# A change to a kernel

A Trainium2 kernel in raw Bass for eight cores. Each change is traced through the code before it is run; then its result is given, and at the end why.

## The inputs

From the reference program:

~~~python
D_MODEL = 1024
BATCH = 8
SEQ = 2048
DEPTH = 1
DEC_BATCH = 128
DEC_SEQ = 8
PAST_LEN = 16384
MIX_WIDTH = D_MODEL
RET_WIDTH = MIX_WIDTH // 2
RET_HEADS = 4
RET_HD = RET_WIDTH // RET_HEADS
CONV_WIDTH = MIX_WIDTH - RET_WIDTH
CONV_K = 3
RET_CHUNK = 128
ROPE_BASE = 10000.0
D_FF = ((8 * D_MODEL + 3 * 256 - 1) // (3 * 256)) * 256
IN_COLS = 4 * RET_WIDTH + 3 * CONV_WIDTH
NORM_EPS = 1e-6
GN_EPS = 1e-5
def setup_inputs(seed: int = 0) -> dict:
    key = jax.random.key(seed)
    ks = jax.random.split(key, 16)
    f32 = jnp.float32
    nrm = lambda k, s, sc: jax.random.normal(k, s, f32) * sc
    return {
        "x_prompt": nrm(ks[0], (BATCH, SEQ, D_MODEL), 1.0),
        "x_sample": nrm(ks[1], (DEC_BATCH, DEC_SEQ, D_MODEL), 1.0),
        "state_conv": nrm(ks[2], (DEPTH, DEC_BATCH, CONV_K - 1, CONV_WIDTH), 1.0),
        "state_ret": nrm(ks[3], (DEPTH, DEC_BATCH, RET_HEADS, RET_HD, RET_HD), 0.5),
        "norm1_g": 1.0 + nrm(ks[4], (DEPTH, D_MODEL), 0.01),
        "w_in": nrm(ks[5], (DEPTH, D_MODEL, IN_COLS), D_MODEL ** -0.5),
        "conv_w": nrm(ks[6], (DEPTH, CONV_K, CONV_WIDTH), 0.5),
        "ret_gn_g": 1.0 + nrm(ks[7], (DEPTH, RET_WIDTH), 0.01),
        "w_out": nrm(ks[8], (DEPTH, MIX_WIDTH, D_MODEL), MIX_WIDTH ** -0.5),
        "norm2_g": 1.0 + nrm(ks[9], (DEPTH, D_MODEL), 0.01),
        "w_gate": nrm(ks[10], (DEPTH, D_MODEL, D_FF), D_MODEL ** -0.5),
        "w_up": nrm(ks[11], (DEPTH, D_MODEL, D_FF), D_MODEL ** -0.5),
        "w_down": nrm(ks[12], (DEPTH, D_FF, D_MODEL), D_FF ** -0.5),
        "norm_f_g": 1.0 + nrm(ks[13], (D_MODEL,), 0.01),
    }
~~~

## The kernel

This version passes the check below. Parts that the changes do not touch are left out, as marked.

~~~python
import numpy as np
from contextlib import ExitStack
import concourse.bass as bass
import concourse.mybir as mybir
from concourse.bass_utils import run_bass_kernel_spmd
F32 = mybir.dt.float32
BF16 = mybir.dt.bfloat16
AF = mybir.ActivationFunctionType
ALU = mybir.AluOpType
D = 1024
SEQ = 2048
NCORES = 8
DEC_PER = 16
DEC_SEQ = 8
PAST_LEN = 16384
H = 4
HD = 128
CW = 512
DFF = 2816
NFC = 22
INC = 3584
NT = 17
SMP = 16
EPS = 1e-6
GN_EPS = 1e-5
NGU = 11
HB = DEC_PER // 2
HALF_POS = SEQ // 2
SOON = 4
LATER = 10
NFA = 8
NFB = NFC - NFA
MIX = [[0, 1, 2, 3], [4, 5, 6, 7], [8, 9, 10, 11], [12, 13, 14, 15], [SMP]]
FFN = [[0, 1, 2, 3], [4, 5, 6, 7], [8, 9, 10], [11, 12, 13], [14, 15, SMP]]
PASSES = FFN + FFN
CLOSING = FFN[-1][-1]
IN_FFN = "FDEUITA"
BQ, BK, BV, BG, BB, BC, BX = range(7)
CONV_BLK = (BC, BX, BB)
LOAD_ORDER = (BQ, BK, BV, BG, BC, BX, BB)
FIRST = ("K0 Y0 K0 X0 Y0 X0 K0 Y0 K0 P0 X0 P0 X0 P0 Y0 Q0 K0 P0 K0 X4 Q0 Y4 Q0*2 K0 P4 Q0 K0 Q0 Q4 Q0 Q4 Q0 R0.00 K0 Q0 "
         "R0.01 Q0 P1 R0.02 Q4 Q0*2 R0.03 R0.10 G4 Y1 X1 C0 Z4 G0 R0.11 P1 C0 G0 X1 G0*2 R0.12 R0.20 C0 R0.04 R0.13 C0*2 "
         "R0.14 P1 Y1 R0.21 C0 R0.22 R0.30 X1 C0 Y1 C0 R0.31 C0*3 R0.23 R0.32 R0.24 X1 C0 P1 R0.33 Y1 ")
MIDDLE = ("Qn Xm Qn {0} Qn {1} Pm {0} {2} Qn J4 Gn Rn.00 Gn Ym Rn.01 {2} Ym Gn {2} Xm Qn Bo Rn.02 Qn No Bo Rn.03 Bo Gn S4 "
# ... lines 45 to 47 left out
LAST = ("G3 Q3*2 G3 Q3 R3.00 Q3 A1 S4*2 L0 G3 Q3 A0 G3 R3.01 B2 S4 R3.02 Q3 B2 N2 R3.03 M2 B2*2 R3.10 N2 Q3 M2 R3.11 Q3 "
         "V4 Q3 R3.12 B2*2 H2 R3.04 H2 B2 N2 M2 R3.13 Q3 H2 R3.20 B2 Q3 R3.14 B4 N2 C3 L0 R3.21 Q3 C3*2 A2 M2 R3.22 L0 C3 "
         "R3.30 C3 B4 R3.23 L0 R3.31 C3 R3.24 C3 R3.32 N4 C3 H2 C3 R3.33 C3 R3.34 C3 M4 H4 C3 ")
DRAIN = ("F0 W0 F0*2 B3 V3 B3 F0 B3 F0 B3 F0 M3 N3 M3 F0 N3 F0 W0 H3 N3 B3 F0 A3 H3 B3 M3 F0 H3 F0*2 N3 B3*2 F0*3 H3 M3 F0 ")
FIRST_PASS = ("F1*4 A4 F1*2 I0*4 F1*2 L0 F1*8 L0 D0*8 T0*4 F2*2 L0 F2*4 I1*4 F2*6 L0 F2*4 D1*8 L0 T1*4 F3*6 I2*3 F3*4 L0 F3*6 "
# ... lines 53 to 78 left out
WORK = _work()
def qstep(g, k):
    if g == 4:
        return k, 0
    return (k // 4, k % 4) if g == 0 else (k % 3, k // 3)
def cstep(g, k):
    if g == 4:
        return None, k
    if g == 0:
        return k % 4, k // 4
    return k // 3, k % 3
def dstep(g, k):
    return (k % 4, k // 4) if g == 0 else (k // 2, k % 2)
def ffn_range(g):
    return (0, NFA) if g < 5 else (NFA, NFC)
def _count():
    bank, tp, so, oo, xo, no, ro, eo, fo, io = {}, {}, {}, {}, {}, {}, {}, {}, {}, {}
    def b(key):
        bank[key] = len(bank)
    for st, g, k in WORK:
        T = PASSES[g] if st in IN_FFN else MIX[g]
# ... lines 100 to 156 left out
BANK, TP, SO, OO, XO, NO, RO, EO, FO, IO = _count()
BY_F = sorted(FO, key=FO.get)
IO_A = [sum(k < len(T) for T in FFN) for k in range(4)]
BY_ON = sorted(OO, key=OO.get)
BY_X = sorted(XO, key=XO.get)
BY_N = sorted(NO, key=NO.get)
def _const_tables():
    half = HD // 2
# ... lines 165 to 170 left out
    for t in range(NT):
# ... lines 172 to 174 left out
        else:
            pos = (PAST_LEN + (p % DEC_SEQ)).astype(np.float32)
            power = (p % DEC_SEQ) + 1.0 - DEC_SEQ
        ang = (pos[:, None] * inv[None, :]).astype(np.float32).astype(np.float64)
        cs[:, t, 0, :] = np.cos(ang)
        cs[:, t, 1, :] = np.sin(ang)
        sig[:, t, :] = gam[None, :] ** (-power[:, None]) * (HD ** -0.5)
        geps[:, t, :] = GN_EPS * gam[None, :] ** (-2.0 * power[:, None])
    j = p[:, None]
    i = p[None, :]
    mask_p = (j <= i).astype(np.float32)
    mask_s = ((j <= i) & (j // DEC_SEQ == i // DEC_SEQ)).astype(np.float32)
    m1 = (p[:, None] // DEC_SEQ == np.arange(DEC_PER)[None, :]).astype(np.float32)
    return cs, sig, geps, mask_p, mask_s, m1, gam ** float(SEQ - HALF_POS), gam ** float(DEC_SEQ)
def build_program():
    _, _, _, _, _, _, g_end, g_smp = _const_tables()
    nc = bass.Bass("TRN2", target_bir_lowering=False)
    def din(name, shape, dt=F32):
        return nc.dram_tensor(name, list(shape), dt, kind="ExternalInput").ap()
    def dout(name, shape, dt=F32):
        return nc.dram_tensor(name, list(shape), dt, kind="ExternalOutput").ap()
    def dtmp(name, shape, dt):
        return nc.dram_tensor(name, list(shape), dt, kind="Internal").ap()
# ... lines 198 to 206 left out
    g2b_d = din("g2b", [128, D])
    gfb_d = din("gfb", [128, D])
    gngT_d = din("gngT", [128, 4])
    cwT_d = din("cwT", [128, 4, 3])
# ... lines 211 to 216 left out
    ident_d = din("ident", [128, 128])
    y_d = dout("y", [NT * 128, D])
    convp_d = dout("convp", [2, CW])
    retp_d = dout("retp", [H, HD, HD])
# ... lines 221 to 224 left out
    with ExitStack() as st:
        def sb(stack, name, shape, dt=F32):
            return stack.enter_context(nc.sbuf_tensor(name, [128] + list(shape), dt))
        def sem(name):
            return st.enter_context(nc.semaphore(name))
        xr = [sb(st, "xr%d" % i, [D]) for i in range(2)]
        junk = sb(st, "junk", [D], BF16)
        identf = sb(st, "identf", [128])
# ... lines 233 to 235 left out
        ms = sb(st, "ms", [3 * NT])
        rstd = sb(st, "rstd", [3 * NT])
        with ExitStack() as mix:
            order = (BG, BQ, BK, BV, BC, BX, BB)
# ... lines 240 to 268 left out
            ST = sb(mix, "ST", [H, 128], BF16)
# ... lines 270 to 279 left out
            gvar = sb(mix, "gvar", [H])
            grstd = sb(mix, "grstd", [H])
            gnmr = sb(mix, "gnmr", [H])
            m1c = sb(mix, "m1c", [DEC_PER])
            halo = sb(mix, "halo", [4, 2])
            convT = sb(mix, "convT", [4, 32])
            sc_tok = xTs
            convs_o = Ccps
            convp_o = u[:, 0:512].rearrange("p (c n) -> p c n", c=4)
            Tst = ra[0][:, :].rearrange("p (h v) -> p h v", h=H)
        ffn = st.enter_context(ExitStack())
        gu = [sb(ffn, "gu%d" % i, [8, 2, 256], BF16) for i in range(4)]
        wdnA = sb(ffn, "wdnA", [NFA, D], BF16)
        gu += [sb(ffn, "gu%d" % i, [8, 2, 256], BF16) for i in (4, 5, 6)]
        h2T = sb(ffn, "h2T", [NT, 8, 128], BF16)
        sgg = [sb(ffn, "sgg%d" % i, [512], BF16) for i in range(2)]
        xr += [sb(ffn, "xr%d" % i, [D]) for i in (2, 3)]
        aT = sb(ffn, "aT", [2 * NFA, 512], BF16)
        gu += [sb(ffn, "gu%d" % i, [8, 2, 256], BF16) for i in (7, 8, 9, 10)]
        wdnB = sb(ffn, "wdnB", [NFB, D], BF16)
        gfb = sb(ffn, "gfb_sb", [D])
        banks = [st.enter_context(nc.psum_tensor("pb%d" % i, [128, 512], F32)) for i in range(4)]
        pS = st.enter_context(nc.psum_tensor("pS", [128, 4, 128], F32))
        pO = st.enter_context(nc.psum_tensor("pO", [128, 4, 128], F32))
        pI = st.enter_context(nc.psum_tensor("pI", [128, 4, 128], F32))
        pT = st.enter_context(nc.psum_tensor("pT", [128, 8, 128], BF16))
        id_in, g1_in, g2_in, gf_in, const_in = sem("id_in"), sem("g1_in"), sem("g2_in"), sem("gf_in"), sem("const_in")
        w_in_in = [sem("w_in_in%d" % i) for i in range(7)]
        w_out_in = sem("w_out_in")
        gu_in = [sem("gu_in%d" % j) for j in range(NGU)]
        wdn_in = [sem("wdn_in%d" % i) for i in range(4)]
        xin_in = [sem("xin_in%d" % i) for i in range(2)]
        x_first = [sem("x_first%d" % i) for i in range(3)]
        xr_in = [sem("xr_in%d" % i) for i in range(2)]
        xb_in = [sem("xb_in%d" % i) for i in range(4)]
        cs_in = [sem("cs_in%d" % i) for i in range(3)]
        decay_in = sem("decay_in")
        rf_in = [sem("rf_in%d" % i) for i in range(2)]
        h2T_in = [sem("h2T_in%d" % i) for i in range(5)]
        sc_in, h1_in = sem("sc_in"), sem("h1_in")
        g1_full, g1_done = sem("g1_full"), sem("g1_done")
        x2_out = [sem("x2_out%d" % i) for i in range(2)]
        rf_out = [sem("rf_out%d" % i) for i in range(2)]
        y_out = [sem("y_out%d" % i) for i in range(4)]
        xs_out = [sem("xs_out%d" % i) for i in range(4)]
        h2_out = [sem("h2_out%d" % i) for i in range(2)]
        cvp_out, cvs_out, rp_out = sem("cvp_out"), sem("cvs_out"), sem("rp_out")
        bank_full = [sem("bank_full%d" % i) for i in range(4)]
        pt_full, s_full, o_full, i_full = sem("pt_full"), sem("s_full"), sem("o_full"), sem("i_full")
        bank_free = [sem("bank_free%d" % i) for i in range(4)]
        pt_free, s_free, o_free = sem("pt_free"), sem("s_free"), sem("o_free")
        sq_done = [sem("sqx_done"), sem("sqh_done"), sem("sqy_done")]
        rbf_done, warm = sem("rbf_done"), sem("warm")
        identb_done, hb0_done, hb3_done, y_done = sem("identb_done"), sem("hb0_done"), sem("hb3_done"), sem("y_done")
        ag_done, convT_done, own = sem("ag_done"), sem("convT_done"), sem("dve_own")
        qk_done, vblk_done, gn_done, pool_own = sem("qk_done"), sem("vblk_done"), sem("gn_done"), sem("pool_own")
        rs_done = [sem("rsx_done"), sem("rsh_done"), sem("rsy_done")]
        block = st.enter_context(nc.Block())
        def filled(e, key):
            n = BANK[key]
            e.wait_ge(bank_full[n % 4], n // 4 + 1)
            return banks[n % 4]
        def drained(e, key):
            n = BANK[key]
            e.wait_ge(bank_free[n % 4], n // 4 + 1)
        def free_sem(key):
            return bank_free[BANK[key] % 4]
        def turned(e, key):
            e.wait_ge(pt_full, TP[key] + 1)
        def turned_out(e, key):
            e.wait_ge(pt_free, TP[key] + 1)
        def h1(g):
            return h1s if g == 4 else h1T[g % 2]
        def slot(t):
            return 4 if t == SMP else t % 4
        def cols(t):
            return slice(0, 128) if t == SMP else slice(128 * (t % 4), 128 * (t % 4) + 128)
        def before(seq, t):
            i = seq.index(t)
            return seq[i - 1] if i else None
        def x_buf(i):
            if 2 <= i < 5:
                return (xr[0][:, :], xr[1][:, :], Rf[0][:, :, :].rearrange("p b v -> p (b v)"))[i - 2], x_first[i - 2], 16
            n = i if i < 2 else i - 3
            return xin[n % 2][:, :], xin_in[n % 2], 16 * (n // 2 + 1)
        def h2_stored(e, n):
            for i in range(2):
                e.wait_ge(h2_out[i], 16 * ((n + 2 - i) // 2))
        def a_slot(g, fc):
            return NFA * (g % 2) + fc if g < 5 else fc % (2 * NFA)
        def h1_in_place(e, t):
            if ("x", t) in TP:
                turned_out(e, ("x", t))
            else:
                e.wait_ge(h1_in, 16 * (XO[t] - 4))
        def last_conv(g):
            return ("c", 4, None, 2) if g == 4 else ("c", g, 3, 2)
        def tensor_program(pe):
            def bank_for(key):
                n = BANK[key]
                if n >= 4:
                    pe.wait_ge(bank_free[n % 4], n // 4)
                return banks[n % 4], bank_full[n % 4]
            def dense(key, chunks, N):
                bk, done = bank_for(key)
                for i, (lhsT, rhs) in enumerate(chunks):
                    ins = pe.matmul(bk[:, 0:N], lhsT=lhsT, rhs=rhs, start=(i == 0), stop=(i == len(chunks) - 1))
                ins.then_inc(done, 1)
            def dense4(key, w):
                bk, done = bank_for(key)
                for c in range(4):
                    for kc in range(8):
                        ins = pe.matmul(bk[:, c * 128:(c + 1) * 128], lhsT=w[:, kc, c * 128:(c + 1) * 128],
                                        rhs=h1s[:, kc, :], start=(kc == 0), stop=(kc == 7))
                ins.then_inc(done, 1)
            def turn(key, count, src):
                n = TP[key]
                if n:
                    pe.wait_ge(pt_free, n)
                for a in range(count):
                    ins = pe.transpose(out=pT[:, a, :], in_=src(a), identity=identb[:, :])
                ins.then_inc(pt_full, 1)
# ... lines 402 to 407 left out
            for stage, g, k in WORK:
                T = PASSES[g] if stage in IN_FFN else MIX[g]
                N = 128 * len(T)
# ... lines 411 to 450 left out
                elif stage == "R":
# ... lines 452 to 463 left out
                    elif r == 2:
                        pe.wait_ge(s_free, SO[t] + 1)
                        drained(pe, ("q", t, BV))
                        if OO[t]:
                            pe.wait_ge(o_free, OO[t])
# ... lines 469 to 484 left out
                elif stage == "S":
# ... lines 486 to 507 left out
                    elif k == 10:
                        pe.wait_ge(s_free, SO[SMP] + 1)
                        drained(pe, ("xt", 7))
                        pe.wait_ge(o_free, OO[SMP])
                        for h in range(4):
# ... lines 513 to 519 left out
                elif stage == "B":
# ... lines 521 to 524 left out
                    turned_out(pe, ("on", t))
                    drained(pe, last_conv(g))
                    dense(("o", t, half), [(src[:, kc, cols(t)], w_out[half][:, kc, :]) for kc in range(8)], 512)
                elif stage == "F":
# ... lines 529 to 536 left out
                elif stage == "D":
# ... lines 538 to 543 left out
                    for fc in range(f0, f1):
                        if k == 0 and fc in (f0, f1 - 2, f1 - 1):
                            drained(pe, ("f", g, max(fc, f1 - 3), 1))
                        ins = pe.matmul(bk[:, :], lhsT=aT[:, a_slot(g, fc), s * 128:(s + 1) * 128],
                                        rhs=wd[:, fc - f0, half * 512:(half + 1) * 512], start=(fc == f0), stop=(fc == f1 - 1))
                    ins.then_inc(done, 1)
        def scalar_program(act):
            prior = []
            def square(kind, n, col, src):
                if prior:
                    act.wait_ge(*prior.pop())
                prior.append((sq_done[kind], n + 1))
                c = kind * NT + col
                act.activation(out=junk[:, :], in_=src, func=AF.Square, scale=1.0 / 32.0,
                               accum_out=ss[:, c:c + 1]).then_inc(sq_done[kind], 1)
            act.wait_ge(pool_own, 1)
            act.activation(out=junk[:, 0:4], in_=mhalf[:, :], func=AF.Silu).then_inc(warm, 1)
            prior.append((warm, 1))
            def normed(t):
                act.wait_ge(gn_done, OO[t] + 1)
                prior_tile = before(BY_ON, t)
                if prior_tile is not None:
                    turned(act, ("on", prior_tile))
                for h in range(4):
                    ins = act.activation(out=on[:, h * 128:(h + 1) * 128], in_=pO[:, h, :], func=AF.Identity,
                                         scale=grstd[:, h:h + 1], bias=gnmr[:, h:h + 1])
                ins.then_inc(o_free, 1)
            for stage, g, k in WORK:
                T = PASSES[g] if stage in IN_FFN else MIX[g]
                N = 128 * len(T)
# ... lines 574 to 606 left out
                elif stage == "C":
                    cc, i = cstep(g, k)
                    if i == 0:
                        bk = filled(act, ("c", g, cc, 0))
                        if 0 < g < 4:
                            drained(act, ("c", g - 1, cc, 2))
                        dst = Ccps[:, :, :] if g == 4 else Ccp[cc][:, :]
                        act.activation(out=dst, in_=bk[:, :], func=AF.Copy).then_inc(free_sem(("c", g, cc, 0)), 1)
# ... lines 615 to 643 left out
                elif stage == "N":
                    t = T[k]
                    drained(act, ("o", t, 1))
                    square(1, NO[t], t, xr[NO[t] % 2][:, :])
                elif stage == "M":
                    t = T[k]
                    drained(act, ("o", t, 1))
                    act.dma_start(out=x2_s[t], in_=xr[NO[t] % 2][:, :]).then_inc(x2_out[NO[t] % 2], 16)
                elif stage == "H":
                    t = T[k]
                    act.wait_ge(hb3_done, NO[t] + 1)
                    act.dma_start(out=h2_s[t], in_=hb3[NO[t] % 2][:, :]).then_inc(h2_out[NO[t] % 2], 16)
                elif stage == "F" and k % 2 == 0:
# ... lines 657 to 659 left out
                    if n >= 2:
                        drained(act, ("f",) + BY_F[n - 2] + (1,))
                    act.activation(out=sgg[n % 2][:, 0:N], in_=bk[:, 0:N], func=AF.Silu).then_inc(free_sem(("f", g, fc, 0)), 1)
                elif stage == "E":
                    t = T[k]
                    drained(act, ("d", g, k, 0))
                    if t == CLOSING:
                        act.wait_ge(*prior.pop())
                        for half in range(2):
                            drained(act, ("d", g, k, half))
                            part = slice(half * 512, (half + 1) * 512)
                            c = 2 * NT + t if half == 0 else 3 * NT
                            act.activation(out=junk[:, part], in_=xr[k][:, part], func=AF.Square, scale=1.0 / 32.0,
                                           accum_out=ss[:, c:c + 1]).then_inc(sq_done[2], 1)
                    else:
                        drained(act, ("d", g, k, 1))
                        square(2, EO[t], t, xr[k][:, :])
        def vector_program(dve):
            owned = [0]
            def mark(ins):
                owned[0] += 1
                ins.then_inc(own, 1)
            def settle():
                dve.wait_ge(own, owned[0])
# ... lines 684 to 697 left out
            def gated(t, dst, gate):
                turned(dve, ("on", t))
                if 4 <= t < SMP:
                    filled(dve, ("o", t - 4, 1))
                for h in range(4):
                    ins = dve.scalar_tensor_tensor(out=dst[:, h, cols(t)], in0=pT[:, h, :], scalar=gngT[:, h:h + 1],
                                                   in1=gate[:, h, cols(t)], op0=ALU.mult, op1=ALU.mult)
                ins.then_inc(pt_free, 1)
            def taps(out, src, cc, L):
                mark(dve.tensor_scalar(out=out, in0=src(2), scalar1=cwT[:, cc, 2:3], scalar2=None, op0=ALU.mult))
                for j in (1, 0):
                    settle()
                    mark(dve.scalar_tensor_tensor(out=out, in0=src(j), scalar=cwT[:, cc, j:j + 1], in1=out,
                                                  op0=ALU.mult, op1=ALU.add))
            dve.wait_ge(id_in, 16)
            dve.tensor_copy(out=identb[:, :], in_=identf[:, :]).then_inc(identb_done, 1)
            dve.wait_ge(g1_done, 2)
            for stage, g, k in WORK:
                T = PASSES[g] if stage in IN_FFN else MIX[g]
                N = 128 * len(T)
                if stage == "Y":
                    t = T[k]
                    i = XO[t]
                    dve.wait_ge(rs_done[0], i + 1)
                    if 0 < i < 6:
                        turned(dve, ("x", BY_X[i - 1]))
                    elif i:
                        h1_in_place(dve, BY_X[i - 1])
                    dve.scalar_tensor_tensor(out=hb0[:, :], in0=x_buf(i)[0], scalar=rstd[:, t:t + 1], in1=g1b[:, :],
                                             op0=ALU.mult, op1=ALU.mult).then_inc(hb0_done, 1)
                elif stage == "Z":
                    bk = filled(dve, "z")
                    dve.wait_ge(const_in, 80)
                    dve.tensor_copy(out=us[:, :, 0:2], in_=bk[:, 0:128].rearrange("p (b j) -> p b j", j=2)
                                    ).then_inc(free_sem("z"), 1)
                    drained(dve, "z")
                elif stage == "Q":
                    blk, s = qstep(g, k)
                    t = T[s]
                    if blk != BV:
# ... lines 738 to 745 left out
                        dve.tensor_tensor(out=ra[i % 2][:, :].rearrange("p (h t d) -> p h t d", h=4, t=2), in0=ps4, in1=cos,
                                          op=ALU.mult)
                        dve.tensor_tensor(out=rm[i % 2][:, :].rearrange("p (h t d) -> p h t d", h=4, t=2),
                                          in0=ps4[:, :, ::-1, :], in1=sin, op=ALU.mult).then_inc(free_sem(("q", t, blk)), 1)
                elif stage == "C" and g == 4:
                    cc, i = cstep(g, k)
                    u3 = us[:, :, :].rearrange("p (c b) l -> p c b l", c=4)
                    if i == 1:
                        drained(dve, ("c", 4, None, 0))
                        bk = filled(dve, ("c", 4, None, 1))
                        dve.tensor_tensor(out=us[:, :, 2:10], in0=bk[:, :].rearrange("p (b l) -> p b l", l=DEC_SEQ),
                                          in1=Ccps[:, :, :].rearrange("p c (b l) -> p (c b) l", l=DEC_SEQ),
                                          op=ALU.mult).then_inc(free_sem(("c", 4, None, 1)), 1)
                        drained(dve, ("c", 4, None, 1))
                        for c in range(4):
                            taps(Ccps[:, c, :].rearrange("p (b l) -> p b l", l=DEC_SEQ),
# ... lines 762 to 764 left out
                    elif i == 2:
                        bk = filled(dve, ("c", 4, None, 2))
                        settle()
                        dve.tensor_tensor(out=oTs[:, 4:8, :], in0=bk[:, :].rearrange("p (c n) -> p c n", c=4),
                                          in1=Ccps[:, :, :], op=ALU.mult).then_inc(free_sem(("c", 4, None, 2)), 1)
                elif stage == "C":
                    cc, i = cstep(g, k)
# ... lines 772 to 777 left out
                    elif i == 1:
                        if g == 0:
                            settle()
                            mark(dve.memset(u[:, 0:2], 0.0))
                        drained(dve, ("c", g, cc, 0))
                        bk = filled(dve, ("c", g, cc, 1))
                        dve.tensor_tensor(out=u[:, 2:514], in0=bk[:, :], in1=Ccp[cc][:, :],
                                          op=ALU.mult).then_inc(free_sem(("c", g, cc, 1)), 1)
                        drained(dve, ("c", g, cc, 1))
                        settle()
                        taps(Ccp[cc][:, :], lambda j: u[:, j:j + 512], cc, 512)
# ... lines 789 to 798 left out
                    else:
# ... lines 800 to 803 left out
                        dve.tensor_tensor(out=oT[:, 4 + cc, :], in0=bk[:, :], in1=Ccp[cc][:, :],
                                          op=ALU.mult).then_inc(free_sem(("c", g, cc, 2)), 1)
                elif stage == "V":
                    nr = 32 if g == 4 else 2
# ... lines 808 to 811 left out
                elif stage == "R":
                    s, r = divmod(k, 5)
                    t = T[s]
                    if r == 1:
# ... lines 816 to 818 left out
                        dve.tensor_tensor(out=ST[:, :, :], in0=pS[:, :, :],
                                          in1=maskp[:, :].unsqueeze(1).to_broadcast([128, 4, 128]),
                                          op=ALU.mult).then_inc(s_free, 1)
                    elif r == 2:
                        spread(t)
                    elif r == 4:
                        drained(dve, ("g", g, 3))
                        gated(t, oT, sgT)
                elif stage == "S":
                    if k == 1:
                        dve.wait_ge(s_full, SO[SMP] + 1)
                        dve.tensor_tensor(out=STs[:, :, :], in0=pS[:, :, :],
                                          in1=masks[:, :].unsqueeze(1).to_broadcast([128, 4, 128]),
                                          op=ALU.mult).then_inc(s_free, 1)
                    elif 2 <= k < 10:
                        it = k - 2
                        for q4 in range(2):
                            bk = filled(dve, ("st", it, q4))
                            part = Rf[it % 2][:, 4 * q4:4 * q4 + 4, :]
                            dve.scalar_tensor_tensor(out=part, in0=part, scalar=float(g_smp[it // 2]),
                                                     in1=bk[:, :].rearrange("p (b v) -> p b v", b=4),
                                                     op0=ALU.mult, op1=ALU.add).then_inc(free_sem(("st", it, q4)), 1)
                    elif k == 10:
                        spread(SMP)
                    elif k == 12:
                        drained(dve, ("g", 4, 0))
                        gated(SMP, oTs, sgTs)
                elif stage == "B":
                    s, half = divmod(k, 2)
                    t = T[s]
                    n = NO[t]
                    bk = filled(dve, ("o", t, half))
                    dve.wait_ge(xr_in[n % 2], 16 * (n // 2 + 1))
                    part = xr[n % 2][:, half * 512:(half + 1) * 512]
                    dve.tensor_tensor(out=part, in0=bk[:, :], in1=part, op=ALU.add).then_inc(free_sem(("o", t, half)), 1)
                elif stage == "M":
                    t = T[k]
                    n = NO[t]
                    dve.wait_ge(g2_in, 16)
                    dve.wait_ge(rs_done[1], n + 1)
                    if n >= 2:
                        dve.wait_ge(h2_out[n % 2], 16 * (n // 2))
                    dve.scalar_tensor_tensor(out=hb3[n % 2][:, :], in0=xr[n % 2][:, :], scalar=rstd[:, NT + t:NT + t + 1],
                                             in1=g2b[:, :], op0=ALU.mult, op1=ALU.mult).then_inc(hb3_done, 1)
                elif stage == "F" and k % 2:
                    fc = ffn_range(g)[0] + k // 2
                    drained(dve, ("f", g, fc, 0))
                    bk = filled(dve, ("f", g, fc, 1))
                    dve.tensor_tensor(out=aT[:, a_slot(g, fc), 0:N], in0=bk[:, 0:N], in1=sgg[FO[g, fc] % 2][:, 0:N],
                                      op=ALU.mult).then_inc(free_sem(("f", g, fc, 1)), 1)
                elif stage == "D":
                    s, half = dstep(g, k)
                    bk = filled(dve, ("d", g, s, half))
                    dve.wait_ge(xb_in[s], 16 * IO[g, s])
                    part = xr[s][:, half * 512:(half + 1) * 512]
                    dve.tensor_tensor(out=part, in0=bk[:, :], in1=part, op=ALU.add).then_inc(free_sem(("d", g, s, half)), 1)
                elif stage == "U":
                    t = T[k]
                    dve.wait_ge(gf_in, 16)
                    dve.wait_ge(rs_done[2], EO[t] + 1)
                    c = 2 * NT + t
                    for part in (slice(0, 512), slice(512, 1024)) if t == CLOSING else (slice(0, 1024),):
                        dve.scalar_tensor_tensor(out=xr[k][:, part], in0=xr[k][:, part], scalar=rstd[:, c:c + 1],
                                                 in1=gfb[:, part], op0=ALU.mult, op1=ALU.mult).then_inc(y_done, 1)
        def gpsimd_program(pool):
            owned = [0]
            def mark(ins):
                owned[0] += 1
                ins.then_inc(pool_own, 1)
            def settle():
                pool.wait_ge(pool_own, owned[0])
            def load_w_in(blk):
                pool.dma_start(out=w_in[blk][:, :, :], in_=w_in_d[:, blk * 512:(blk + 1) * 512].rearrange("(kc p) n -> p kc n", p=128)
                               ).then_inc(w_in_in[blk], 16)
            def load_gu(j):
                if j == 0:
                    filled(pool, ("g", 3, 3))
                elif j < 4:
                    filled(pool, ("q", 15, BV))
                elif j == 4:
                    filled(pool, ("o", 15, 1))
                    pool.wait_ge(hb3_done, NT)
                    h2_stored(pool, NT - 1)
                    pool.wait_ge(rp_out, 16)
                    pool.wait_ge(cvp_out, 16)
                for tt, src in enumerate((w_gate_d, w_up_d)):
                    pool.dma_start(out=gu[j][:, :, tt, :], in_=src[:, j * 256:(j + 1) * 256].rearrange("(kc p) n -> p kc n", p=128)
                                   ).then_inc(gu_in[j], 16)
            def power(kind, n, t):
                c = kind * NT + t
                pool.wait_ge(sq_done[kind], n + 1)
                mark(pool.tensor_scalar(out=ms[:, c:c + 1], in0=ss[:, c:c + 1], scalar1=EPS, scalar2=None, op0=ALU.add))
                settle()
                pool.tensor_tensor(out=rstd[:, c:c + 1], in0=ms[:, c:c + 1], in1=mhalf[:, 0:1],
                                   op=ALU.pow).then_inc(rs_done[kind], 1)
            def head_norm(t):
                n = OO[t]
                pool.wait_ge(ag_done, n + 1)
                if n:
                    pool.wait_ge(o_free, n)
                pool.wait_ge(decay_in, 32)
                pool.tensor_tensor(out=gvar[:, :], in0=bnag[:, :, 1], in1=geps[:, t, :], op=ALU.add)
                mark(pool.tensor_scalar(out=gnmr[:, :], in0=bnag[:, :, 0], scalar1=-1.0, scalar2=None, op0=ALU.mult))
                settle()
                mark(pool.tensor_tensor(out=grstd[:, :], in0=gvar[:, :], in1=mhalf[:, :], op=ALU.pow))
                settle()
                pool.tensor_tensor(out=gnmr[:, :], in0=gnmr[:, :], in1=grstd[:, :], op=ALU.mult).then_inc(gn_done, 1)
            mark(pool.memset(mhalf[:, :], -0.5))
            mark(pool.memset(qf[0:1, 0, :], 1.0))
            settle()
            paced = None
            for stage, g, k in WORK:
                T = PASSES[g] if stage in IN_FFN else MIX[g]
                if stage == "X":
                    power(0, XO[T[k]], T[k])
                elif stage == "K" and k < 7:
                    load_w_in(LOAD_ORDER[k])
                elif stage == "K":
                    half = k - 7
# ... lines 938 to 940 left out
                elif stage == "Q":
                    blk, s = qstep(g, k)
                    t = T[s]
                    if blk != BV:
                        i = RO[t, blk]
                        drained(pool, ("q", t, blk))
                        if 4 <= t < SMP:
                            pool.wait_ge(i_full, t - 3)
# ... lines 949 to 956 left out
                elif stage == "J":
                    it = k
                    h, b0 = it // 2, (it % 2) * HB
                    if it == 0:
                        drained(pool, ("q", SMP, BV))
                        pool.wait_ge(const_in, 80)
                    else:
                        filled(pool, ("st", it - 1, 1))
                    pool.tensor_tensor(out=Vblk[:, :, :],
                                       in0=v_tok[:, 4, h * 128:(h + 1) * 128].unsqueeze(1).to_broadcast([128, HB, 128]),
                                       in1=m1c[:, b0:b0 + HB].unsqueeze(2).to_broadcast([128, HB, 128]),
                                       op=ALU.mult).then_inc(vblk_done, 1)
                elif stage == "S" and k == 10:
                    head_norm(SMP)
                elif stage == "N":
                    power(1, NO[T[k]], T[k])
                elif stage == "E" and T[k] == CLOSING:
                    c = 2 * NT + CLOSING
                    pool.wait_ge(sq_done[2], NT)
                    mark(pool.tensor_scalar(out=ms[:, c:c + 1], in0=ss[:, c:c + 1], scalar1=EPS, scalar2=None, op0=ALU.add))
                    settle()
                    pool.wait_ge(sq_done[2], NT + 1)
                    mark(pool.tensor_tensor(out=ms[:, c:c + 1], in0=ms[:, c:c + 1], in1=ss[:, 3 * NT:3 * NT + 1], op=ALU.add))
                    settle()
                    pool.tensor_tensor(out=rstd[:, c:c + 1], in0=ms[:, c:c + 1], in1=mhalf[:, 0:1],
                                       op=ALU.pow).then_inc(rs_done[2], 1)
                elif stage == "E":
                    power(2, EO[T[k]], T[k])
                elif stage == "F":
                    paced = ("f", g, ffn_range(g)[0] + k // 2, k % 2)
# ... lines 987 to 990 left out
                elif stage == "W":
                    half = k % 2
                    if g:
                        filled(pool, paced)
                    cols_ = slice(half * 512, (half + 1) * 512)
                    if g == 0:
                        filled(pool, last_conv(3))
# ... lines 998 to 1002 left out
        def sync_program(sp):
            def load_x(i):
                dst, arrived, _ = x_buf(i)
                t = BY_X[i]
                sp.dma_start(out=dst, in_=x_d[t * 128:(t + 1) * 128, :]).then_inc(arrived, 16)
            def load_xr(n):
                t = BY_N[n]
                sp.dma_start(out=xr[n % 2][:, :], in_=x_d[t * 128:(t + 1) * 128, :]).then_inc(xr_in[n % 2], 16)
            def load_cs(i):
                part = (slice(0, 4), slice(4, SMP), slice(SMP, NT))[i]
                sp.dma_start(out=cs[:, part, :, :], in_=cs_d[:, part, :, :]).then_inc(cs_in[i], 16)
            def load_state(it):
                h, b0 = it // 2, (it % 2) * HB
                sp.dma_start(out=Rf[it % 2][:, :, :], in_=sr_d[b0:b0 + HB, h, :, :].rearrange("b d v -> d b v")
                             ).then_inc(rf_in[it % 2], 16)
            def at_once(stage, g, k):
                T = PASSES[g] if stage in IN_FFN else MIX[g]
# ... lines 1020 to 1058 left out
                    elif g == 2:
                        h1_in_place(sp, BY_X[-1])
                    elif g == 3:
                        filled(sp, ("o", SMP, 1))
                        for i in range(2):
                            sp.wait_ge(rf_out[i], 64)
                        sp.wait_ge(cvs_out, 16)
                    h2_stored(sp, max(NO[t] for t in T))
                    for t in T:
                        sp.dma_start_transpose(out=h2T[:, t, :, :], in_=h2_s[t]).then_inc(h2T_in[g], 16)
                elif stage == "T":
                    drained(sp, ("d", g, k, 0))
                    drained(sp, ("d", g, k, 1))
                    sp.dma_start(out=x2_s[T[k]], in_=xr[k][:, :]).then_inc(xs_out[k], 16)
                elif stage == "I":
                    if g == 0:
                        sp.wait_ge(hb3_done, NT)
                        for i in range(2):
                            sp.wait_ge(x2_out[i], 16 * ((NT + 1 - i) // 2))
                    elif g <= 5:
                        sp.wait_ge(xs_out[k], 16 * (IO[g, k] - 1))
                    else:
                        sp.wait_ge(y_out[k], 16 * (IO[g, k] - IO_A[k] - 1))
                    if g >= 5:
                        sp.wait_ge(xs_out[k], 16 * IO_A[k])
                    if g == 5 and k == 0:
                        sp.dma_start(out=gfb[:, :], in_=gfb_d).then_inc(gf_in, 16)
                    sp.dma_start(out=xr[k][:, :], in_=x2_s[T[k]]).then_inc(xb_in[k], 16)
            def soon(stage, g, k):
                T = PASSES[g] if stage in IN_FFN else MIX[g]
                if stage == "S" and 2 <= k < 10:
                    it = k - 2
                    h, b0 = it // 2, (it % 2) * HB
                    drained(sp, ("st", it, 0))
                    drained(sp, ("st", it, 1))
                    sp.dma_start(out=rets_d[b0:b0 + HB, h, :, :].rearrange("b d v -> d b v"), in_=Rf[it % 2][:, :, :]
                                 ).then_inc(rf_out[it % 2], 16)
                elif stage == "V":
                    drained(sp, ("v", g))
                    if g == 4:
                        sp.dma_start(out=convs_d, in_=convs_o[0:32, :, :].rearrange("p c n -> p (c n)")).then_inc(cvs_out, 16)
                    else:
                        sp.dma_start(out=convp_d, in_=convp_o[0:2, :, :].rearrange("p c n -> p (c n)")).then_inc(cvp_out, 16)
                elif stage == "R" and k == 17 and g == 3:
                    sp.wait_ge(rbf_done, 16)
                    sp.dma_start(out=retp_d.rearrange("h d v -> d h v"), in_=Tst[:, :, :]).then_inc(rp_out, 16)
                elif stage == "M" and NO[T[k]] + 2 < NT:
                    n = NO[T[k]]
                    sp.wait_ge(hb3_done, n + 1)
                    sp.wait_ge(x2_out[n % 2], 16 * (n // 2 + 1))
                    load_xr(n + 2)
                elif stage == "U":
                    t = T[k]
                    sp.wait_ge(y_done, EO[t] + 1)
                    if t == CLOSING:
                        sp.dma_start(out=y_d[t * 128:(t + 1) * 128, 0:512], in_=xr[k][:, 0:512]).then_inc(y_out[k], 16)
                        sp.wait_ge(y_done, EO[t] + 2)
                        sp.dma_start(out=y_d[t * 128:(t + 1) * 128, 512:1024], in_=xr[k][:, 512:1024]).then_inc(y_out[k], 16)
                    else:
                        sp.dma_start(out=y_d[t * 128:(t + 1) * 128, :], in_=xr[k][:, :]).then_inc(y_out[k], 16)
            def later(stage, g, k):
                if stage == "S" and 2 <= k < 8:
                    it = k - 2
                    sp.wait_ge(rf_out[it % 2], 16 * (it // 2 + 1))
                    load_state(it + 2)
            load_x(0)
            sp.dma_start(out=identf[:, :], in_=ident_d).then_inc(id_in, 16)
            sp.dma_start(out=g1b[0:1, :], in_=g1_d).then_inc(g1_in, 16)
            load_cs(0)
            load_x(1)
            for n in range(len(WORK) + LATER):
                if n < len(WORK):
                    at_once(*WORK[n])
                if SOON <= n < len(WORK) + SOON:
                    soon(*WORK[n - SOON])
                if n >= LATER:
                    later(*WORK[n - LATER])
            for s in range(4):
                sp.wait_ge(y_out[s], 16 * (sum(s < len(T) for T in FFN) + int(s == FFN[-1].index(CLOSING))))
            for q in (cvp_out, cvs_out, rp_out):
                sp.wait_ge(q, 16)
            for s in range(4):
                sp.wait_ge(xs_out[s], 16 * IO_A[s])
            for i in range(2):
                sp.wait_ge(rf_out[i], 64)
        block.tensor(tensor_program)
        block.scalar(scalar_program)
        block.vector(vector_program)
        block.gpsimd(gpsimd_program)
        block.sync(sync_program)
    return nc
_CACHE = {}
def kernel(x_prompt, x_sample, state_conv, state_ret, norm1_g, w_in, conv_w, ret_gn_g, w_out, norm2_g,
           w_gate, w_up, w_down, norm_f_g):
    f = lambda a: np.ascontiguousarray(np.asarray(a, dtype=np.float32))
    x_prompt, x_sample, state_conv, state_ret = f(x_prompt), f(x_sample), f(state_conv), f(state_ret)
    if "nc" not in _CACHE:
        _CACHE["nc"] = build_program()
        _CACHE["consts"] = _const_tables()
    nc = _CACHE["nc"]
    cs, sig, geps, mask_p, mask_s, m1, _, _ = _CACHE["consts"]
    shared = {
        "w_in": f(w_in)[0], "w_out": f(w_out)[0], "w_gate": f(w_gate)[0], "w_up": f(w_up)[0],
        "w_down": f(w_down)[0],
        "g1": f(norm1_g)[0:1],
        "g2b": np.ascontiguousarray(np.broadcast_to(f(norm2_g)[0][None, :], (128, D))),
        "gngT": np.ascontiguousarray(f(ret_gn_g)[0].reshape(4, 128).T),
        "cwT": np.ascontiguousarray(f(conv_w)[0].reshape(3, 4, 128).transpose(2, 1, 0)),
        "gfb": np.ascontiguousarray(np.broadcast_to(f(norm_f_g)[None, :], (128, D))),
        "cs": cs, "sig": sig, "geps": geps, "mask_p": mask_p, "mask_s": mask_s, "m1": m1,
        "ident": np.eye(128, dtype=np.float32),
    }
    in_maps = []
# ... lines 1172 to 1179 left out
    R = res.results
    y_prompt = np.stack([R[c]["y"][:SEQ] for c in range(NCORES)], 0)
    y_sample = np.concatenate([R[c]["y"][SEQ:].reshape(DEC_PER, DEC_SEQ, D) for c in range(NCORES)], 0)
    convp = np.stack([R[c]["convp"] for c in range(NCORES)], 0)[None]
    retp = np.stack([R[c]["retp"] for c in range(NCORES)], 0)[None]
    convs = np.concatenate([R[c]["convs"].reshape(DEC_PER, 2, CW) for c in range(NCORES)], 0)[None]
    rets = np.concatenate([R[c]["rets"] for c in range(NCORES)], 0)[None]
    return (y_prompt.astype(np.float32), y_sample.astype(np.float32), convp.astype(np.float32),
            retp.astype(np.float32), convs.astype(np.float32), rets.astype(np.float32))
~~~

## The check

Each version is built for the chip and then run in the instruction-level simulator with its race detector on. The run must end, and the outputs must be finite and agree with the reference within bounds. A version can fail by a data race, a semaphore race, a deadlock, NaN or inf, wrong values, a read of memory that it has not written, or a refusal by the build. The simulator fills memory that was never written with NaN and refuses most reads of bytes that still belong to an earlier tile.

## Change 1, to the kernel above

~~~diff
--- before.py
+++ after.py
@@ -332,6 +332,7 @@
         rbf_done, warm = sem("rbf_done"), sem("warm")
         identb_done, hb0_done, hb3_done, y_done = sem("identb_done"), sem("hb0_done"), sem("hb3_done"), sem("y_done")
         ag_done, convT_done, own = sem("ag_done"), sem("convT_done"), sem("dve_own")
+        closing_g = sem("closing_g")
         qk_done, vblk_done, gn_done, pool_own = sem("qk_done"), sem("vblk_done"), sem("gn_done"), sem("pool_own")
         rs_done = [sem("rsx_done"), sem("rsh_done"), sem("rsy_done")]
         block = st.enter_context(nc.Block())
@@ -875,11 +876,19 @@
                 elif stage == "U":
                     t = T[k]
                     dve.wait_ge(gf_in, 16)
-                    dve.wait_ge(rs_done[2], EO[t] + 1)
                     c = 2 * NT + t
-                    for part in (slice(0, 512), slice(512, 1024)) if t == CLOSING else (slice(0, 1024),):
-                        dve.scalar_tensor_tensor(out=xr[k][:, part], in0=xr[k][:, part], scalar=rstd[:, c:c + 1],
-                                                 in1=gfb[:, part], op0=ALU.mult, op1=ALU.mult).then_inc(y_done, 1)
+                    if t == CLOSING:
+                        dve.wait_ge(sq_done[2], NT)
+                        dve.tensor_tensor(out=gfb[:, :], in0=xr[k][:, :], in1=gfb[:, :], op=ALU.mult).then_inc(closing_g, 1)
+                        dve.wait_ge(closing_g, 1)
+                        dve.wait_ge(rs_done[2], EO[t] + 1)
+                        for part in (slice(0, 512), slice(512, 1024)):
+                            dve.tensor_scalar(out=gfb[:, part], in0=gfb[:, part], scalar1=rstd[:, c:c + 1], scalar2=None,
+                                              op0=ALU.mult).then_inc(y_done, 1)
+                    else:
+                        dve.wait_ge(rs_done[2], EO[t] + 1)
+                        dve.scalar_tensor_tensor(out=xr[k][:, :], in0=xr[k][:, :], scalar=rstd[:, c:c + 1],
+                                                 in1=gfb[:, :], op0=ALU.mult, op1=ALU.mult).then_inc(y_done, 1)
         def gpsimd_program(pool):
             owned = [0]
             def mark(ins):
@@ -1111,9 +1120,9 @@
                     t = T[k]
                     sp.wait_ge(y_done, EO[t] + 1)
                     if t == CLOSING:
-                        sp.dma_start(out=y_d[t * 128:(t + 1) * 128, 0:512], in_=xr[k][:, 0:512]).then_inc(y_out[k], 16)
+                        sp.dma_start(out=y_d[t * 128:(t + 1) * 128, 0:512], in_=gfb[:, 0:512]).then_inc(y_out[k], 16)
                         sp.wait_ge(y_done, EO[t] + 2)
-                        sp.dma_start(out=y_d[t * 128:(t + 1) * 128, 512:1024], in_=xr[k][:, 512:1024]).then_inc(y_out[k], 16)
+                        sp.dma_start(out=y_d[t * 128:(t + 1) * 128, 512:1024], in_=gfb[:, 512:1024]).then_inc(y_out[k], 16)
                     else:
                         sp.dma_start(out=y_d[t * 128:(t + 1) * 128, :], in_=xr[k][:, :]).then_inc(y_out[k], 16)
             def later(stage, g, k):
~~~

### Trace

1. The diff by hunk.
 - Hunk 1 adds one semaphore, `closing_g`.
 - Hunk 2 splits stage U on the vector engine. For `CLOSING` (tile 16, slot k = 2 of pass 9) it waits `sq_done[2] >= NT`, multiplies all 1024 columns of `xr[2]` into `gfb`, and increments and waits `closing_g`. It then waits `rs_done[2]` and scales `gfb` in two halves, with `y_done` on each. Other tiles keep the old instruction.
 - Hunk 3 makes the two closing stores read `gfb` instead of `xr[k]`.

2. Semaphore `closing_g`. It is incremented once by the tensor_tensor and waited at 1 by the same engine. U for `CLOSING` is reached once: `CLOSING = FFN[-1][-1]` = 16, and U has its closing tile in the second sweep, where y is written. The printed names come to 105 semaphores before the change, against the 256 on the core, of which some are reserved. One more fits, and the count closes.

3. Values on `sq_done[2]`. Scalar stage E increments it once for each non-closing tile through `square(2, EO[t], ...)`, and twice for the closing tile. The Pool branch waits `NT` = 17, then `NT + 1` = 18, so the closing tile has EO = 16: sixteen earlier squares, then half 0 gives 17 and half 1 gives 18. All increments come from the one scalar engine, whose queue is strict FIFO, and each ordinary square waits for its predecessor through `prior`. The value 17 therefore has one meaning: the square of columns 0:512 of `xr[2]` is complete. No semaphore race arises here.

4. What does 17 order? For half 0 the scalar engine runs `drained(act, ("d", g, k, half))` with half = 0, then the Square with `c = 2 * NT + t`. That wait proves that the vector engine's add into `xr[2][:, 0:512]` finished, since the add carries `.then_inc(free_sem(("d", g, s, half)), 1)`. In the loop's second trip the scalar engine waits `drained` with half = 1, after the increment to 17 has been issued. So 17 says nothing about the bank of `("d", 9, 2, 1)`.

   A note on the key: E tests `("d", g, k, 0)` with k as the slot, and D uses `s, half = dstep(g, k)`, which gives (2, 0) for k = 4 and (2, 1) for k = 5. They name the same drains.

5. Who writes columns 512:1024? Stage D, k = 5, on the vector engine: `part = xr[s][:, half * 512:(half + 1) * 512]`, with `dve.tensor_tensor(out=part, in0=bk[:, :], in1=part, op=ALU.add)`. The new reader is `dve.tensor_tensor(out=gfb[:, :], in0=xr[k][:, :], in1=gfb[:, :], op=ALU.mult)`, covering 0:1024. Both run on one engine, with D before U in program order: the old U needed 18, which needs D's half 1.

6. Does program order on the vector engine suffice? The Trainium skill's VectorE page says that the drain between vector operations does not make a same-engine read after write safe; without a semaphore the tail of a just-written tile was measured stale. The kernel itself follows this: `drained(dve, ("c", g, cc, 1))` stands between writing `u` and `taps`, and `settle()` stands between successive taps. So a completion wait is needed between D's half-1 add and the new read.

7. Is such a wait present by another route? Before the new read, U waits `gf_in >= 16`, which is incremented by the load in stage I at pass 5, k = 0, and is unrelated. Next is `sq_done[2] >= 17`, which covers half 0 only.
 - The previous U stages, for tiles 14 and 15, wait `rs_done[2]` up to 16. Those come from `power(2, ...)` after squares 1 to 16, whose scalar waits are on `("d", 9, 0, *)` and `("d", 9, 1, *)` and earlier passes.
 - None of these includes the increment for `("d", 9, 2, 1)`. The old code's first wait, `rs_done[2] >= EO[t] + 1`, did: the Pool engine raises it only after 18, and 18 follows the scalar engine's wait on half 1. The diff moved that wait below the multiplication.

   `_work` is partly left out, so the exact stages between D5 and U2 are not visible; but no vector stage printed waits on that bank's free count, and BANK keys after it are not shown to be waited on by U. The half-1 read is unordered.

8. How does the schedule look near the end? The scalar engine can finish the half-0 square while the tensor engine is still running the half-1 matmuls. The vector engine then waits `filled` for half 1, issues its add, passes `gf_in` and `sq_done[2] >= 17`, both already met, and, if no other stage lies between, issues the multiplication straight behind the add. The two touch 512 columns on 128 partitions with no completion wait between them. That would be the back-to-back case of step 6.

9. The remaining places.
 - `gfb` written in place: earlier readers are the U stages of tiles 14 and 15 and before, on the same engine, reads before a later write. The vector engine is in-order and its queue is FIFO, so those reads are started ahead. No later U uses `gfb` as a gain, since EO = 16 is the last.
 - The two tensor_scalar instructions read `gfb` after `closing_g >= 1`, and `rstd[:, 50:51]` after `rs_done[2] >= 17`. Both are ordered.
 - The scalar engine's half-1 Square only reads `xr[2]`, as the multiplication does, so those two do not conflict.

10. Stores and operands. The first store waits `y_done >= EO + 1` = 17 and reads `gfb[:, 0:512]`; the second waits 18 and reads the other half. `y_done` still receives 16 + 2 = 18, and the final waits on `y_out` are unchanged. All operands are fp32 in SBUF on full partitions, and `[128, 1]` is a legal scalar. The arithmetic, (x·g)·rstd, differs only by rounding.

11. Weighing. The layout, counts and algebra hold. The one fault is the full-width read of `xr[2]` behind a wait that covers only half 0: the half-1 add and the new multiplication are a write and a read of the same bytes with no completion wait between them. It stands on every schedule that the printed waits allow, and no deadlock or build refusal comes ahead of it. The forecast is a data race reported on `xr[2][:, 512:1024]`.

Verdict before the run: it fails with a data race (chance of passing: 7 in 100).

### Result

The version failed with a data race.

~~~text
RaceCondition: Single-core race (core 0)
READ(xr2) without proper synchronization with prior op WRITE(xr2) which is DVE instruction #697, but this READ is only synchronized with DVE instructions through #696.
Prior Instruction I-8139 : DVE TensorTensor out=[dt.float32@xr2_set+512:[[1024, 128], [1, 512]]] in=[dt.float32@pb3_set:[[512, 128], [1, 512]], dt.float32@xr2_set+512:[[1024, 128], [1, 512]]] op=AluOpType.add  update:S[bank_free3]++1
Current Instruction I-8145 : DVE TensorTensor out=[dt.float32@gfb_sb_set:[[1024, 128], [1, 1024]]] in=[dt.float32@xr2_set:[[1024, 128], [1, 1024]], dt.float32@gfb_sb_set:[[1024, 128], [1, 1024]]] op=AluOpType.mult  update:S[closing_g]++1
~~~

## Trying a fix

Steps 5 to 7 found it: the prior write, DVE #697 (I-8139), is the half-1 add into `xr2_set+512` that increments `bank_free3`. The current read, the full-width multiplication I-8145, is ordered only through #696. A wait on that drain is missing.

~~~diff
--- before.py
+++ after.py
@@ -880,4 +880,5 @@
                     if t == CLOSING:
                         dve.wait_ge(sq_done[2], NT)
+                        drained(dve, ("d", g, k, 1))
                         dve.tensor_tensor(out=gfb[:, :], in0=xr[k][:, :], in1=gfb[:, :], op=ALU.mult).then_inc(closing_g, 1)
                         dve.wait_ge(closing_g, 1)
~~~

The wait counts the half-1 add's own increment, so the multiplication starts after that write has completed; `sq_done[2] >= NT` still covers half 0. The add precedes the wait in vector order, so no deadlock is expected, and this is the last drain of its bank. The remaining risk is the in-place overwrite of `gfb` behind the gain reads of earlier tiles, for which no wait is shown. Chance of passing: 90 in 100.

The patched version passed the check.

The run confirms that ordering the multiplication behind the half-1 add clears the report and that no other fault shows; the patched version was not run on a chip. The patch cures the fault and keeps the early multiplication, giving up only its start before that add completes. "The last drain of its bank" is inferred, since `_work` and `_count` are partly left out. The printed code shows no other place to mend.

## Why change 1 failed

The deciding rule is that program order on the vector engine is no completion: a read of what that engine wrote needs a wait, or an explicit drain, that vouches for its producer. The VectorE page of the Trainium skill gives its ground: the drain between vector operations does not make a same-engine read after write safe. Before the change `rs_done[2] >= EO[t] + 1` protected the read, because Pool raises it only after both closing Squares.

Chip harm is unclear (not run): the page measured stale data in a just-written tail read immediately, while this read passes through columns 0:512 first.

The trace in hindsight. The forecast was right, and steps 4 to 7 reached the cause; step 7 decided it. One false detail in step 7: "The old code's first wait, `rs_done[2] >= EO[t] + 1`". The first was `dve.wait_ge(gf_in, 16)`; the `rs_done` wait came second.

Recounted, 17 and 18, `rstd[:, 50:51]`, and `y_done` 16 + 2 = 18 hold, given EO = 16, which rests on `_count`, partly left out, and is inferred from Pool's waits. Step 8's "straight behind the add" does not hold: five instruction ids lie between I-8139 and I-8145, and the closing U has only two waits ahead of the multiplication, so tile 15's U stands between.

The patched version keeps the in-place `gfb` and its stores, which settles steps 9 and 10 for the check.

To carry over. When a wait is moved below a read, work out which producer each remaining count vouches for; here a count for half a tile did not cover the same engine's add into the other half.
